# A change to a kernel

A Trainium2 kernel in raw Bass. Each change is traced through the code before it is run; then its result is given, and at the end why.

## The inputs

From the reference program:

~~~python
D_MODEL = 1024
BATCH = 1
SEQ = 512
DEPTH = 1
EPS = 1e-6
CHUNK = 128
SSD_INNER = D_MODEL
SSD_HEADDIM = 64
SSD_HEADS = SSD_INNER // SSD_HEADDIM
SSD_GROUPS = 2
SSD_STATE = 128
SSD_CONV = 4
SSD_CONV_DIM = SSD_INNER + 2 * SSD_GROUPS * SSD_STATE
LRU_WIDTH = D_MODEL
LRU_BLOCKS = 4
LRU_BLOCK = LRU_WIDTH // LRU_BLOCKS
LRU_CONV = 4
LRU_C = 8.0
RET_HEADS = 4
RET_QK_DIM = D_MODEL // (2 * RET_HEADS)
RET_V_DIM = D_MODEL // RET_HEADS
RET_WIDTH = RET_HEADS * RET_V_DIM
ROPE_BASE = 10000.0
FFN_DIM = 3 * D_MODEL
FFN_CONV = 3
N_BRANCHES = 3
IN_SPLITS = (SSD_INNER, SSD_CONV_DIM, SSD_HEADS, LRU_WIDTH, LRU_WIDTH,
             RET_HEADS * RET_QK_DIM, RET_HEADS * RET_QK_DIM, RET_WIDTH, RET_WIDTH,
             N_BRANCHES * D_MODEL)
IN_PROJ_DIM = sum(IN_SPLITS)
DEPTH_2 = 2
N_A_LAYERS = DEPTH_2 // 2
N_B_LAYERS = DEPTH_2 - N_A_LAYERS
D_FF = 2816
FFN_HALF = 0.5
MEM_TOKENS = 256
MEM_HEADS = 4
MEM_HEAD_DIM = 64
MEM_WIDTH = MEM_HEADS * MEM_HEAD_DIM
def setup_inputs(seed=0):
    out = dict(first_inputs(seed))
    for name, value in second_inputs(seed + 1).items():
        if name != "x":
            out[name + "_2"] = value
    return out
def setup_inputs(seed=0):
    import zlib
    import numpy as np
    out = dict(_drawn_inputs(seed))
    spreads = {}
    factors = {'ssd_conv_b': 2.708,
     'ssd_norm': 3.94,
     'lru_b_a': 8.0,
     'lru_b_i': 8.0,
     'norm_ffn': 2.726,
     'ffn_conv_b': 3.8,
     'mem_norm_g_2': 8.0,
     'g_mem_q_2': 8.0,
     'g_mem_k_2': 8.0,
     'g_q_lora_2': 8.0,
     'g_q_nope_2': 8.0,
     'g_q_rope_2': 8.0,
     'kv_norm_g_2': 8.0,
     'g_ckv_2': 8.0,
     'g_k_nope_2': 8.0,
     'g_k_rope_2': 8.0}
    for name, (base, spread) in spreads.items():
        noise = np.random.default_rng([zlib.crc32(name.encode()), seed]).standard_normal(out[name].shape)
        drawn = base * np.exp(spread * noise) if base else spread * noise
        out[name] = __import__('jax').numpy.asarray(drawn.astype(out[name].dtype))
    for name, factor in factors.items():
        out[name] = (out[name] * factor).astype(out[name].dtype)
    return out
~~~

## The kernel

This version passes the check below. Parts that the changes do not touch are left out, as marked.

~~~python
from contextlib import ExitStack
import numpy as np
import concourse.bass as bass
from concourse import mybir
F32 = mybir.dt.float32
F32R = mybir.dt.float32r
I32 = mybir.dt.int32
ALU = mybir.AluOpType
ACT = mybir.ActivationFunctionType
AX = mybir.AxisListType
P = 128
S = 512
D = 1024
DT = D // P
# ... lines 15 to 19 left out
AUX = 4
# ... lines 21 to 27 left out
MEM, MEM_HEADS, MEM_D = 256, 4, 64
MLA_HEADS, QK_DIM = 6, 192
# ... lines 30 to 48 left out
        self.n, self.t, self.s, self.panels, self.tiles, self.units = n, t, s, panels, tiles, units
def schedule():
    out, n, t, s = {}, 0, 0, 0
    for name, panels, tiles, units in STAGES:
# ... lines 53 to 55 left out
ST, PANELS = schedule()
# ... lines 57 to 76 left out
MEM1_PANEL, MEM1_TILE = (0, 1, 7, 8), (2, 3, 17, 18)
# ... lines 78 to 88 left out
    for rooted, (name, tiles, dim, cols, slots) in enumerate(SMALL_NORMS):
        n = SmallNorm()
        n.tiles, n.dim, n.cols, n.heads = tiles, dim, cols, P // dim if dim < P else 1
# ... lines 92 to 119 left out
class PairedHeads:
    def __init__(self, sems, pairs, chunks, u0, t0, keys, scale, probs, p_tok, stat, cat):
        (self.scored, self.max_ready, self.exp_done, self.prob_ready, self.pt_done, self.pt_copied, self.pv_done,
         self.pv_taken) = sems
        self.pairs, self.chunks, self.u0, self.t0, self.keys, self.scale = pairs, chunks, u0, t0, keys, scale
        self.probs, self.p_tok, self.stat, self.cat = probs, p_tok, stat, cat
# ... lines 126 to 145 left out
        self.sem, self.n, self.reg = sem, 0, None
# ... lines 147 to 156 left out
def build(nc, A, out):
    with ExitStack() as ctx:
        def sb(stack, name, shape, dt=F32):
            return stack.enter_context(nc.sbuf_tensor(name, shape, dt))
        def sem(name):
            return ctx.enter_context(nc.semaphore(name))
# ... lines 163 to 168 left out
        stage = sb(ctx, "stage", [P, 2, S])
        tmp = sb(ctx, "tmp", [P, 4, S])
        cpad = sb(ctx, "cpad", [P, 2, S + 4])
        acc = sb(ctx, "acc", [P, S])
# ... lines 173 to 178 left out
        with ExitStack() as one:
# ... lines 180 to 216 left out
            spare = sb(one, "spare", [P, 2, S])
# ... lines 218 to 222 left out
        with ExitStack() as two:
# ... lines 224 to 228 left out
            with ExitStack() as m:
                probs = sb(m, "probs", [P, 4, S])
                p_tok = sb(m, "p_tok", [P, 2, CH, S])
                qm = sb(m, "qm", [P, 2, S])
                with ExitStack() as a:
                    cat_hi = sb(a, "cat_hi", [P, DT, S], F32R)
                    cat_lo = sb(a, "cat_lo", [P, DT, S], F32R)
                    mem_x = sb(a, "mem_x", [P, DT, MEM])
                    mem_hi = sb(a, "mem_hi", [P, DT, MEM], F32R)
                    mem_lo = sb(a, "mem_lo", [P, DT, MEM], F32R)
                    mem_k = sb(a, "mem_k", [P, 2, MEM])
                    mem_v = sb(a, "mem_v", [P, 2, MEM])
                    mem_vt = sb(a, "mem_vt", [P, 2, MEM])
                with ExitStack() as a:
# ... lines 243 to 248 stand in the diff
                    with ExitStack() as b:
                        mem_x1 = sb(b, "mem_x1", [P, DT, MEM])
                    with ExitStack() as b:
                        q_rope = sb(b, "q_rope", [P, MLA_HEADS // 2, S])
                with ExitStack() as a:
                    mem_probs = sb(a, "mem_probs", [P, 2, S])
                    mem_p_tok = sb(a, "mem_p_tok", [P, 2, MEM // P, S])
        ps = ctx.enter_context(nc.psum_tensor("ps", [P, 8, S], F32))
# ... lines 257 to 262 stand in the diff
        grown = [grown2[:, 0], grown2[:, 1], cpad[:, 0, 4:], cpad[:, 1, 4:]]
        states = [[tmp[:, 0], tmp[:, 1]], [tmp[:, 2], tmp[:, 3]], [spare[:, 0], spare[:, 1]]]
        rope_in = [cpad[:, 0, 4:], cpad[:, 1, 4:], stage[:, 0], stage[:, 1]]
        rope2, angle, turns = cpad[:, :, 4:], ckv[:, 0], ckv[:, 1]
        ret_out = [[stage[:, 0], stage[:, 1]], [cpad[:, 0, 4:], cpad[:, 1, 4:]]]
# ... lines 268 to 275 stand in the diff
        h2_hi, h2_lo = mid_hi[:, H2:], mid_lo[:, H2:]
        class Joined:
            def __init__(self, first, last):
# ... lines 279 to 294 left out
        side_loaded = sem("side_loaded")
# ... lines 296 to 300 left out
        panel_done = sem("panel_done")
        drained = sem("drained")
# ... lines 303 to 305 left out
        acc_ready = sem("acc_ready")
# ... lines 307 to 309 left out
        h_ready = sem("h_ready")
        aux_done = sem("aux_done")
        aux_used = sem("aux_used")
# ... lines 313 to 336 left out
        ret_masked = sem("ret_masked")
        ret_done = sem("ret_done")
        lat_ready = sem("lat_ready")
# ... lines 340 to 345 stand in the diff
        def attention_sems(kind):
            return [sem(f"{kind}_scored"),
                    sem(f"{kind}_max_ready"),
# ... lines 349 to 354 left out
        mem_sems = attention_sems("mem")
        all_keys = lambda u: MEM
        mem_first = PairedHeads(mem_sems, MEM_HEADS // 2, 2, 0, 0, lambda q: MEM, MEM_D ** -0.5, probs, p_tok, 80,
                                lambda t: (cat_hi[:, CONV_T + t], cat_lo[:, CONV_T + t]))
        mla_sems = attention_sems("mla")
        mem_pairs = PairedHeads(mem_sems, MEM_HEADS // 2, 2, 2 * mem_first.steps, MEM_HEADS // 2, lambda q: MEM, MEM_D ** -0.5,
# ... lines 361 to 379 left out
        eps_col = small[:, 160:161]
        whole = [(5, 0), (6, 0), (7, 0), (6, WIDTH[1])]
        def bank(t):
            return ps[:, t % BANKS]
# ... lines 384 to 387 left out
        def vcol(name, c, i=None, step=0):
            return col(vec, VCOL[name] + c, i, step)
# ... lines 390 to 451 left out
        def _(pool):
# ... lines 453 to 466 left out
            pool.dma_start(rope_r[:], A["rope_r"]).then_inc(side_loaded, 16)
            pool.wait_ge(side_loaded, 16)
            pool.dma_start(tmp[:], A["ret_decay"]).then_inc(side_loaded, 16)
            pool.wait_ge(side_loaded, 32)
# ... lines 471 to 475 left out
            pool.dma_start(mem_x[:], A["mem"]).then_inc(side_loaded, 16)
            pool.wait_ge(side_loaded, 48)
            pool.dma_start(krope[:, 0].bitcast(I32), A["positions"].to_broadcast([P, S])).then_inc(side_loaded, 16)
            pool.wait_ge(side_loaded, 64)
# ... lines 480 to 483 left out
            pool.dma_start(mem_x1[:], A["mem"]).then_inc(side_loaded, 16)
            pool.wait_ge(side_loaded, 80)
            split_run("mla")
        @block.tensor
        def _(pe):
# ... lines 489 to 594 left out
            def memory_sum(value):
                pe.wait_ge(acc_ready, value)
                nc.tensor.matmul(aux_tile()[:, 0:MEM], ONES, acc[:, 0:MEM], start=True, stop=True).then_inc(aux_done, 1)
# ... lines 598 to 654 left out
            st, conv0 = ST["lru"], 0
# ... lines 656 to 675 left out
            def br1_tiles(first, last):
                st = ST["br1"]
                for j in range(first, last):
                    tile_part(st.n + j, st.t + j, br_hi, br_lo, 0, 1, KB,
                              ready=(posted, lambda k: ST["lru"].s + k + 1) if j == 0 else None)
# ... lines 681 to 702 left out
            pe.wait_ge(aux_used, turned)
# ... lines 704 to 764 left out
            pe.wait_ge(aux_used, aux[0])
# ... lines 766 to 786 left out
            for half in range(2):
                for part in range(4):
                    n = st.n + 4 * half + part
                    pe.wait_ge(lo_of(n), split_count(n))
                    for c in range(CH):
# ... lines 792 to 794 left out
                        for k in range(2):
                            cols = slice(S * k, S * k + S)
# ... lines 797 to 801 left out
                    mm.then_inc(panel_done, 1)
# ... lines 803 to 807 left out
            pe.wait_ge(aux_used, aux[0])
# ... lines 809 to 853 left out
            gemm("f1_in", h_hi, h_lo, new_x("wo"), after_first=late_sum)
            gemm("f1_out", mid1_hi, mid1_lo, (posted, lambda k: ST["f1_in"].s + k + 1), F1)
# ... lines 856 to 863 stand in the diff
                mm.then_inc(aux_done, 1)
            ffn("s0a", new_x("f1_out"), True)
            def conv_part(st, j, ready=None, middle=None):
                tile_part(st.n + j, st.t + j, h_hi, h_lo, 0, 1, KB, ready=ready, between=(KB // 2, middle) if middle else None)
            for j in range(6):
                conv_part(ST["conv0"], j, new_x("s0a_out") if j == 0 else None)
# ... lines 870 to 873 left out
            memory_sum(5)
            for j in range(3):
                conv_part(ST["conv1"], j)
            hs[0] += DT
            for j in range(4):
                tile_part(ST["mem0"].n + j, ST["mem0"].t + j, mem_hi, mem_lo, 0, 1, KB, ready=(h_ready, h_tile), cols=MEM)
# ... lines 880 to 886 stand in the diff
                if k:
                    pe.wait_ge(mem_first.exp_done, mem_first.count(k - 1, 1))
                else:
                    pe.wait_ge(aux_used, aux[0])
                memory_scores(mem_first, mem_k, k, FIRST_SCORES)
# ... lines 892 to 933 left out
            for g in range(3):
# ... lines 935 to 941 left out
                mm.then_inc(panel_done, 1)
# ... lines 943 to 948 left out
            def v_turned_tiles(first):
                for hd in range(first, first + 2):
                    t = st.t + V_TILE[hd]
                    bank_free(t)
                    pe.wait_ge(drained, ST["ukv"].t + 2 * hd + 2)
# ... lines 954 to 956 left out
            def mem1_gemm(j):
                tile_part(st.n + MEM1_PANEL[j], st.t + MEM1_TILE[j], mem1_hi, mem1_lo, 0, 1, KB, ready=(h_ready, h_tile),
                          cols=MEM)
            def uq_gemm(g):
# ... lines 961 to 968 left out
                mm.then_inc(panel_done, 1)
# ... lines 970 to 1036 left out
            def pair_values(at_step):
                a, k = STEPS[at_step]
                if a is mem_pairs and a.ends_pair(k):
                    memory_values_of(a, mem_v1, k, out_bank(a.pair(k)))
# ... lines 1041 to 1052 stand in the diff
            assert (last_norms - 4) % 4 == TURNED[0] - AUX
            pe.wait_ge(aux_used, last_norms - 2)
            for at_step, (a, k) in enumerate(STEPS):
                if at_step == 2:
                    pe.wait_ge(aux_used, last_norms)
# ... lines 1058 to 1067 left out
        def _(act):
            norms, aux = [0], [0]
            def split(n, i=None, step=0):
                if n >= PANELS:
                    return
                r = n % RAW
                act.wait_ge(w_loaded[r], at(16 * (n // RAW + 1), i, 4 * step))
                if n >= HL:
                    act.wait_ge(panel_done, at(n - HL + 1, i, step))
                nc.scalar.activation(w_hi[:, n % HL], raw[:, r], ACT.Copy).then_inc(hi_ready, 1)
            def drain(n, t, dst, i=None, step=0, tstep=0, func=ACT.Copy, rows=slice(0, P), cols=S, bias=0.0, scale=1.0, src=None):
                act.wait_ge(panel_done, at(n + 1, i, step))
                src = bank(t) if src is None else src
                nc.scalar.activation(dst, src[rows, 0:cols], func, bias=bias, scale=scale).then_inc(drained, 1)
# ... lines 1082 to 1085 left out
            def gemm(name, dst, func=ACT.Copy, parts=1, groups=None):
                st = ST[name]
                def body(i, o):
                    for b in range(4):
# ... lines 1090 to 1092 left out
                        if n < PANELS - 1 or i is not None:
                            drain(n, st.t + 4 * o + b, dst(4 * o + b, i), i, 4 * parts, 4, func)
# ... lines 1095 to 1107 left out
            def root(dim=D, cols=S, dst=rstd):
                act.wait_ge(ss_done, norms[0] + 1)
                nc.scalar.activation(dst[:, 0:cols], ps[:, AUX, 0:cols], ACT.Sqrt, bias=eps_col, scale=1.0 / dim)\
                    .then_inc(rms_done, 1)
                norms[0] += 1
            def round_squares(r, *tiles):
                for j, tile in enumerate(tiles):
                    nc.scalar.activation(square_slot[square_of(r, j)], tile, ACT.Square).then_inc(act_squared, 1)
            def round_root(r):
                aux[0] += 1
                act.wait_ge(aux_done, aux[0])
                nc.scalar.activation(rows_rstd[r % 2], ps[0:96, AUX + (aux[0] - 1) % 4], ACT.Sqrt, bias=eps_col[0:96],
                                     scale=1.0 / (P if by_head(r) else 64)).then_inc(rows_rooted, 1)
            def roots(*names):
                for name in names:
                    n = NORM[name]
                    aux[0] += 1
# ... lines 1125 to 1134 stand in the diff
                act.wait_ge(a.max_ready, a.count(k, side))
                if 2 * k + side >= slots:
                    act.wait_ge(a.pt_done, a.count(k, side) - slots)
                for e in range(a.chunks):
                    ins = nc.scalar.activation(a.prob(k, side)[:, w * e:w * e + w], src[:, w * e:w * e + w], ACT.Exp,
                                               bias=small[:, a.columns(k, side, 0, e)], scale=a.scale,
                                               accum_out=small[:, a.columns(k, side, 1, e)])
                ins.then_inc(a.exp_done, 1)
            def copy_turned(a, k, side, src):
                w = a.width(k)
                act.wait_ge(a.pt_done, a.count(k, side))
                nc.scalar.activation(a.p_tok[:, side, 0:w // P, a.queries(k)],
                                     src[:, 0:a.chunks * w].rearrange("p (c n) -> p c n", n=P * a.chunks), ACT.Copy)\
                    .then_inc(a.pt_copied, 1)
            act.wait_ge(w_loaded[0], 16)
            nc.scalar.activation(w_hi[:, 0, 0:HEAD], raw[:, 0, 0:HEAD], ACT.Copy).then_inc(head_hi, 1)
            act.wait_ge(gain_loaded, 16)
            for k in range(DT):
                act.wait_ge(x_loaded[k // 2], 16)
                nc.scalar.activation(u_hi[:, k], x[:, k], ACT.Copy, scale=vcol("norm_mix", k)).then_inc(u_cast, 1)
                if k == 0:
                    nc.scalar.activation(w_hi[:, 0, HEAD:], raw[:, 0, HEAD:], ACT.Copy).then_inc(hi_ready, 1)
            split(1)
            for k in range(DT):
                if k == DT // 2:
                    split(2)
                nc.scalar.activation(x_squares[k], x[:, k], ACT.Square).then_inc(act_squared, 1)
# ... lines 1162 to 1164 left out
            nc.scalar.activation(small[0:16, 8:9], vcol("ssd_a_log", 0)[0:16], ACT.Exp).then_inc(sp_exp, 1)
# ... lines 1166 to 1170 left out
            for j in range(DT):
# ... lines 1172 to 1174 left out
                nc.scalar.activation(xb_hi[:, j], xb[:, j], ACT.Copy).then_inc(xb_cast, 1)
                if j == DT - 1:
                    split(st.n + j + 1)
                if j == 1:
                    act.wait_ge(drained, st.t)
                if j:
                    drain(st.n + j - 1, st.t + j - 1, sg[:, j - 1], func=ACT.Sigmoid)
            drain(st.n + DT - 1, st.t + DT - 1, sg[:, DT - 1], func=ACT.Sigmoid)
# ... lines 1183 to 1186 left out
            for b in range(LRU_BLOCKS):
                n, t = st.n + 3 * b, st.t + 6 * b
                split(n + 2)
                for m in range(2):
# ... lines 1191 to 1193 left out
                    for g in range(2):
                        drain(n, t + 2 * m + g, tmp[:, m + 2 * g], func=ACT.Tanh, bias=half_bias[g][:, j:j + 1], scale=0.5,
                              src=lru_bank(b, 2 * m + g))
                    act.wait_ge(drained, t + 2 * m + 1)
                    nc.scalar.activation((acc, rstd)[m][:], tmp[:, m], ACT.Exp, bias=neg_rate[:, j:j + 1],
                                         scale=neg_rate[:, j:j + 1])
                    nc.scalar.activation(tmp[:, m], tmp[:, m], ACT.Tanh, bias=half_rate[:, j:j + 1],
                                         scale=half_rate[:, j:j + 1]).then_inc(lru_gate, 1)
                split(n + 3)
                for m in range(2):
                    act.wait_ge(lru_gate, 4 * b + m + 1)
                    nc.scalar.activation(spare[:, m], tmp[:, m], ACT.Sqrt, scale=0.25).then_inc(lru_gate, 1)
                for j in range(2):
                    drain(n + 1 + j, t + 4 + j, stage_slot(st.s + 2 * b + j), func=ACT.Gelu_apprx_tanh,
# ... lines 1208 to 1216 left out
            def xbc_body(i, o):
                for b in range(4):
                    c = 4 * o + b
                    split(st.n + c + 2, i, 4)
                    drain(st.n + c, st.t + c, pad_of(c, i), i, 4, 4)
# ... lines 1222 to 1228 left out
            drain(n, t, decay[0:16, 0], func=ACT.Identity, rows=slice(0, 16), bias=vcol("ssd_dt_bias", 0)[0:16])
# ... lines 1230 to 1233 left out
            for j in range(DT):
                if j:
                    split(st.n + j + 1)
                drain(st.n + j, st.t + j, stage_slot(st.s + j))
# ... lines 1238 to 1240 left out
            act.wait_ge(aux_used, aux[0] - DT)
            nc.scalar.activation(tok[:, 2:4], tok[:, 2:4], ACT.Exp).then_inc(tail_done, 1)
            act.wait_ge(posted, ST["br1"].s + DT)
            def gate_out(j):
                drain(st.n + j, st.t + (j if j < 2 else 2 * j - 1), sg[:, j])
            def pair_out(p):
                dst = stage_slot(st.s + p)
                act.wait_ge(y_done, 2 * p + 2)
                nc.scalar.activation(dst, bank(st.t + (2 + 2 * p if p < DT - 2 else DT + p)), ACT.Copy).then_inc(drained, 1)
            gate_out(0)
            for hd in range(SSD_HEADS):
# ... lines 1252 to 1254 left out
                for c in range(CH):
                    ins = nc.scalar.activation(decay[:, hd % 4, P * c:P * c + P], spread_bank(hd)[:, P * c:P * c + P], ACT.Relu,
                                               bias=acs_tok[:, 16 * c + hd:16 * c + hd + 1], scale=-1.0)
                ins.then_inc(fall_ready, 1)
                act.wait_ge(fall_ready, hd + 1)
                nc.scalar.activation(decay[:, hd % 4], decay[:, hd % 4], ACT.Exp, scale=-1.0).then_inc(decay_done, 1)
# ... lines 1261 to 1277 left out
            act.wait_ge(drained, st.t + st.tiles)
            st = ST["v"]
            def v_drains(half, first, last):
                for c in range(first, last):
                    if c < CH - 1:
                        act.wait_ge(v_done, 3 * half + c + 1)
                    else:
                        act.wait_ge(panel_done, st.n + 4 * half + 4)
                    nc.scalar.activation(v_tok[:, c, S * half:S * half + S], bank(st.t + 4 * half + c), ACT.Copy)\
                        .then_inc(drained, 1)
            def branch_gate(half):
                tiles = sg[:, 4 * half:4 * half + 4]
                nc.scalar.activation(tiles, tiles, ACT.Sigmoid).then_inc(gate0_ready, 1)
# ... lines 1291 to 1305 left out
            for j in range(DT):
# ... lines 1307 to 1311 left out
                drain(st.n + j, st.t + j, rope_in[j % 4])
            st = ST["ret"]
            def g_drain(j):
                k = st.n + g_panel(j)
                split(k + 1)
                drain(k, st.t + g_tile(j), sgl[:, j], func=ACT.Silu)
            def gate2_drain(c):
                k = st.n + gate2_panel(c)
                split(k + 1)
                drain(k, st.t + gate2_tile(c), qk[:, c // 2 + 4 * (c % 2)], func=ACT.Sigmoid)
            def ret_drains(hd):
# ... lines 1323 to 1325 left out
                for j in range(2):
                    act.wait_ge(ret_done, 2 * hd + j + 1)
                    nc.scalar.activation(ret_out[hd % 2][j], bank(st.t + ret_tile(hd, j)), ACT.Copy).then_inc(drained, 1)
# ... lines 1329 to 1363 left out
            def silus(name, first=None):
                gates(name, ACT.Silu, lambda c, i: act.wait_ge(drained, at(ST[name].t + 2 * c + 1, i, 4)), first)
# ... lines 1366 to 1368 left out
            def two_roots():
                act.wait_ge(ms_ready, 1)
                nc.scalar.activation(spare[:, 1], spare[:, 1], ACT.Sqrt).then_inc(rms_done, 1)
# ... lines 1372 to 1374 left out
            ffn("s0a", two_roots)
            for n in range(ST["conv0"].n, ST["mem0"].n):
# ... lines 1377 to 1392 stand in the diff
                split(ST["conv"].n + j + 1)
                if j == 1:
# ... lines 1395 to 1420 left out
            aux[0] += 1
            st = ST["ukv"]
# ... lines 1423 to 1428 stand in the diff
                    round_squares(1, *(k_nope[:, hd] for hd in range(3)))
                for m in range(4):
                    hd = 2 * g + m // 2
                    drain(st.n + g, st.t + 4 * g + m, (q_nope if m % 2 else k_nope)[:, hd])
            st = ST["uq"]
            def v_copies(first):
                for hd in range(first, first + 2):
                    act.wait_ge(v_turned, hd + 1)
                    nc.scalar.activation(v_mla[:, :, P * hd:P * hd + P],
                                         bank(st.t + V_TILE[hd]).rearrange("p (c n) -> p c n", n=P), ACT.Copy)\
                        .then_inc(drained, 1)
            def uq_drain(g):
                n = st.n + UQ_PANEL[g]
                split(n + 1)
                if g == 1:
                    act.wait_ge(h_ready, 5 * DT)
                for k in range(2 * g, min(2 * g + 2, 9)):
                    drain(n, st.t + UQ_TILE[k], q_rope[:, k - 2] if 2 <= k < 5 else q_nope[:, k if k < 2 else k - 3])
            def mem1_drain(j):
                n = st.n + MEM1_PANEL[j]
                split(n + 1)
                drain(n, st.t + MEM1_TILE[j], mem_k1[:, j] if j < 2 else mem_vt1[:, j - 2], cols=MEM)
            def drained_up_to(tile):
                act.wait_ge(drained, st.t + tile + 1)
            round_root(1)
            aux[0] += 3
            act.wait_ge(drained, st.t)
            round_squares(2, *(k_nope[:, hd] for hd in range(3, 6)))
# ... lines 1457 to 1463 stand in the diff
            uq_drain(0)
            v_copies(2)
# ... lines 1466 to 1469 left out
            drained_up_to(UQ_TILE[3])
            uq_drain(2)
            drained_up_to(UQ_TILE[4])
            round_squares(4, *(q_rope[:, j] for j in range(3)))
            uq_drain(4)
            drained_up_to(UQ_TILE[5])
# ... lines 1476 to 1479 left out
            drained_up_to(UQ_TILE[7])
# ... lines 1481 to 1498 left out
        def _(dve):
# ... lines 1500 to 1502 left out
            def done(ins):
                steps.up(ins)
                dve.wait_ge(dve_step, steps.value())
            def split(n, i=None, step=0):
                if n >= PANELS or split_by_pool(n):
                    return
                dve.wait_ge(hi_ready, at(n + 1, i, step))
                v.tensor_tensor(w_lo[:, n % HL], raw[:, n % RAW], w_hi[:, n % HL].bitcast(F32), ALU.subtract)\
                    .then_inc(lo_ready, 1)
            def halves(hi, lo, src, sem=None):
                done(v.tensor_copy(hi, src))
                ins = v.tensor_tensor(lo, src, hi.bitcast(F32), ALU.subtract)
                if sem is None:
                    done(ins)
                else:
                    ins.then_inc(sem, 1)
            def drained_tile(t, i=None, step=0):
                dve.wait_ge(drained, at(t + 1, i, step))
            def x_gemm(name, post, nsteps, parts=1, groups=None):
                st = ST[name]
                split(st.n + 1)
                def body(i, o):
                    for b in range(4):
# ... lines 1526 to 1530 left out
                        else:
                            dve.wait_ge(panel_done, PANELS)
# ... lines 1533 to 1552 left out
            def square_sum(src, final, cols=S, scratch=None):
                sq = (tmp[:, 3] if scratch is None else scratch)[:, 0:cols]
                done(v.tensor_tensor(sq, src, src, ALU.mult))
                ins = v.tensor_tensor(acc[:, 0:cols], acc[:, 0:cols], sq, ALU.add)
                if final is None:
                    done(ins)
                else:
                    ins.then_inc(final, 1)
            def clear_acc():
                done(v.memset(acc[:], 0.0))
# ... lines 1563 to 1566 left out
            def scaled(n, t, dst, i=None, step=0, scale=rstd[:]):
                dve.wait_ge(panel_done, at(n + 1, i, step))
                v.tensor_tensor(dst, bank(t), scale, ALU.mult).then_inc(drained, 1)
            def times_gain(hi, lo, src, gain, sem):
# ... lines 1571 to 1609 left out
            def squares(name, *tiles):
                n = NORM[name]
                for j, tile in enumerate(tiles):
                    v.tensor_tensor(tmp[:, n.slots[j], 0:n.cols], tile, tile, ALU.mult).then_inc(sq_ready, 1)
            def reciprocals(*names):
                for name in names:
# ... lines 1616 to 1618 left out
                    v.reciprocal(small[:, n.stats], small[:, n.stats]).then_inc(aux_used, 1)
# ... lines 1620 to 1641 left out
            def attended(a, tile, src):
                dve.wait_ge(a.pv_done, a.t0 + tile + 1)
                hi, lo = a.cat(tile)
# ... lines 1645 to 1705 left out
            drained_to = [acc[:], cpad[:, 0, 4:], cpad[:, 1, 4:], stage[:, 0], stage[:, 1], spare[:, 0], spare[:, 1], tmp[:, 0]]
# ... lines 1707 to 1896 left out
            def rope_first(i):
                a, b, dst = rope_in[2 * i % 4], rope_in[2 * i % 4 + 1], 4 * (i % 2) + 2 * (i // 2)
                dve.wait_ge(drained, ST["qk"].t + 2 * i + 2)
# ... lines 1900 to 1915 left out
            dve.wait_ge(side_loaded, 32)
# ... lines 1917 to 1931 left out
            def ret_squares(hd):
# ... lines 1933 to 1936 left out
                dve.wait_ge(acc_ready, hd + 1)
# ... lines 1938 to 2000 left out
            def unnormed(c, i):
# ... lines 2002 to 2007 left out
                v.tensor_tensor(spare[:, 0], spare[:, 0], z, ALU.add).then_inc(tile_squared, 1)
# ... lines 2009 to 2022 left out
            def last_normed(c, i):
                xt = pick(x, c, i, 4)
                done(v.scalar_tensor_tensor(out=xt, in0=xt, scalar=vcol("norm_final", c, i, 4), in1=rstd[:],
                                            op0=ALU.mult, op1=ALU.mult))
            def swiglu(name, first=None, scale=rstd[:], behind=None, cut=None):
# ... lines 2028 to 2032 left out
                repeat(dve, name, 4, two_halves(name, lambda n, t, c, g, i: scaled(n, t, g, i, 4, scale), mid,
                                                first, scale, behind), (steps, 4), first is not None, cut)
            def ffn(name, gain, first=reciprocal_root, scale=rstd[:], behind=None, cut=None, old=None):
# ... lines 2036 to 2058 stand in the diff
                              src[:, 0:MEM].rearrange("p (c n) -> p c n", n=P)).then_inc(aux_used, 1)
            def memory_gain(which, l):
                return [vcol(f"g_mem_{which}_2", l)]
            ffn("s0a", gain2(0, 1), two_roots, spare[:, 1], last_root, old=last_normed)
            gc, conv = tmp[:, 0], tmp[:, 1]
            def conv_part(st, j, part, head):
                p = 3 * (j - head) + part
                if p or st is not ST["conv0"]:
                    split(st.n + p + 1)
                if part == 0:
                    scaled(st.n + p, st.t + p, gc)
                    return
                scaled(st.n + p, st.t + p, stage[:, part - 1])
                drained_tile(st.t + p)
                if part == 1:
                    done(v.tensor_tensor(cpad[:, j % 2, 4:], gc, stage[:, 0], ALU.mult))
                    convolve(conv, cpad[:, j % 2], 3, lambda k, c, i, s: vcol("conv_w_2", CONV_T * k + c, i, s), None,
                             j, None, 0, None, 2)
                else:
                    done(v.tensor_tensor(conv, conv, stage[:, 1], ALU.mult))
                    halves(cat_hi[:, j], cat_lo[:, j], conv, posted)
            st = ST["conv0"]
# ... lines 2081 to 2110 stand in the diff
                        maxima(mem_first, j - 2, side, FIRST_SCORES[side])
                    for side in range(2):
                        probabilities(mem_first, j - 2, side)
                if j == 6:
                    attended(mem_first, 0, FIRST_OUT)
                conv_part(st, 3 + j // 3, j % 3, 3)
            attended(mem_first, 1, FIRST_OUT)
            clear_acc()
# ... lines 2119 to 2132 left out
            def rotary_tables(c):
                if c == 0:
                    dve.wait_ge(side_loaded, 64)
# ... lines 2136 to 2160 left out
            small_norm("ckv", [ckv[:, 0], ckv[:, 1]], [vcol("g_ckv_2", 0), vcol("g_ckv_2", 1)])
            small_norm("krope", [krope[:, 0]], [vcol("g_k_rope_2", 0)])
            small_results()
            for k in range(2):
                halves(lat_hi[:, k], lat_lo[:, k], ckv[:, k], lat_ready if k else None)
# ... lines 2166 to 2169 left out
            scaled(st.n + 3, st.t + 3, qm[:, 0])
            split(st.n + 5)
            reciprocals("cq")
# ... lines 2173 to 2180 stand in the diff
                halves(cq_hi[:, k], cq_lo[:, k], cq[:, k], lat_ready if k == 2 else None)
            def turn(tile):
                turned = aux_tile()
                done(v.tensor_tensor(turned, turned, rope2[:, 1], ALU.mult))
# ... lines 2185 to 2192 stand in the diff
            round_reciprocal(3)
            round_norms(*memory_gain("q", 1), qm[:, 0], qm[:, 1])
            round_norms(*memory_gain("k", 1), mem_k1_whole)
            dve.wait_ge(sin_done, 1)
            turn(krope[:, 0])
            round_reciprocal(4)
            round_norms(gr, *(q_rope[:, j] for j in range(3)))
# ... lines 2200 to 2205 stand in the diff
            def pair_outs(at_step):
# ... lines 2207 to 2217 stand in the diff
                    if at_step + 1 < len(STEPS):
                        pair_max(at_step + 1, side)
                if at_step < 2:
# ... lines 2221 to 2224 left out
            clear_acc()
# ... lines 2226 to 2238 left out
def wide(w, to=P):
# ... lines 2240 to 2242 left out
def weight_stream(I):
# ... lines 2244 to 2268 left out
    uq = I["w_uq_2"].reshape(-1, MLA_HEADS, QK_DIM)
    uq = np.concatenate([uq[:, :2, :P].reshape(-1, 2 * P), uq[:, :, P:].reshape(-1, MLA_HEADS * 64),
# ... lines 2271 to 2286 left out
    uq = [blocks_of([blk(uq, k, c) for c in range(2 * g, min(2 * g + 2, 9)) for k in range(3)]) for g in range(5)]
# ... lines 2288 to 2309 left out
def kernel(**inputs):
    from concourse import bacc
    from concourse.bass_utils import run_bass_kernel_spmd
    I = {k: np.asarray(a) for k, a in inputs.items()}
# ... lines 2314 to 2321 left out
    tiles = lambda a: a.reshape(a.shape[-2], DT, P).transpose(2, 1, 0)
# ... lines 2323 to 2333 left out
~~~

## The check

Each version is built for the chip and then run in the instruction-level simulator with its race detector on. The run must end, and the outputs must be finite and agree with the reference within bounds. A version can fail by a data race, a semaphore race, a deadlock, NaN or inf, wrong values, a read of memory that it has not written, or a refusal by the build. The simulator fills memory that was never written with NaN and refuses most reads of bytes that still belong to an earlier tile.

## Change 1, to the kernel above

~~~diff
--- before.py
+++ after.py
@@ -243,6 +243,7 @@
                     cq = sb(a, "cq", [P, 3, S])
                     lat_hi = sb(a, "lat_hi", [P, 2, S], F32R)
                     lat_lo = sb(a, "lat_lo", [P, 2, S], F32R)
+                    mem_k1 = sb(a, "mem_k1", [P, 2, MEM])
                     q_nope = sb(a, "q_nope", [P, MLA_HEADS, S])
                     k_nope = sb(a, "k_nope", [P, MLA_HEADS, S])
                     v_mla = sb(a, "v_mla", [P, CH, MLA_HEADS * P])
@@ -257,6 +258,7 @@
         square_slot = [tmp[:, j] for j in range(4)] + [stage[:, j] for j in range(2)] + [acc[:]]
         rows_rstd = [ckv[0:96, j] for j in range(2)]
         u_hi, u_lo = br_hi, br_lo
+        mem_squares = probs[:].rearrange("p a (b n) -> p (a b) n", n=MEM)
         half_rate, neg_rate, half_bias = small[:, 0:8], small[:, 64:72], (small[:, 48:56], small[:, 56:64])
         acs = acc[0:SSD_HEADS]
         dt_tok, acs_tok, tail, whole_chunk = (tok[:, k] for k in range(4))
@@ -268,8 +270,9 @@
         x_squares = [tmp[:, k] for k in range(4)] + [stage[:, k] for k in range(2)] + [acc[:], spare[:, 0]]
         by_token = lambda ap: ap.rearrange("p a (b n) -> p (a b) n", n=MEM)
         mem1_hi, mem1_lo = by_token(h_hi[:, 4:8]), by_token(h_lo[:, 4:8])
-        mem_k1, mem_v1 = (spare[:, j].rearrange("p (a n) -> p a n", n=MEM) for j in range(2))
-        mem_k_whole, mem_k1_whole = mem_k[:].rearrange("p a n -> p (a n)"), spare[:, 0]
+        mem_v1 = spare[:, 1].rearrange("p (a n) -> p a n", n=MEM)
+        mem_k_whole, mem_k1_whole = (k[:].rearrange("p a n -> p (a n)") for k in (mem_k, mem_k1))
+        mem_root = spare[:, 0, 0:MEM]
         mem_vt1 = rstd[:].rearrange("p (a n) -> p a n", n=MEM)
         cq_hi, cq_lo = h_hi[:, 0:3], h_lo[:, 0:3]
         H2 = F2 - DT
@@ -340,6 +343,9 @@
         sin_in = sem("sin_in")
         sin_done = sem("sin_done")
         rows_rooted = sem("rows_rooted")
+        mem_squared = sem("mem_squared")
+        mem_cast = sem("mem_cast")
+        mem_scaled = sem("mem_scaled")
         mem_rms = sem("mem_rms")
         act_squared = sem("act_squared")
         v_turned = sem("v_turned")
@@ -856,8 +862,8 @@
             def ffn(name, ready, two=False, h=(h_hi, h_lo), mid=(mid_hi, mid_lo)):
                 gemm(name + "_in", *h, ready, after_first=lambda: late_sum(two))
                 gemm(name + "_out", *mid, (posted, lambda k: ST[name + "_in"].s + k + 1), F2)
-            def memory_turned(drained_to, v_in, j):
-                pe.wait_ge(drained, drained_to)
+            def memory_turned(v_in, j, ready):
+                pe.wait_ge(*ready)
                 dst = aux_tile()
                 for c in range(MEM // P):
                     mm = nc.tensor.transpose(dst[:, P * c:P * c + P], v_in[:, j, P * c:P * c + P], IDENT)
@@ -880,7 +886,7 @@
             conv_part(ST["conv"], 0)
             round_sums(0)
             for j in range(2):
-                memory_turned(ST["mem0"].t + 3 + j, mem_vt, j)
+                memory_turned(mem_vt, j, (drained, ST["mem0"].t + 3 + j))
             conv_part(ST["conv"], 1)
             round_spread(0)
             def first_scores(k):
@@ -1041,12 +1047,12 @@
                 elif a.ends_pair(k):
                     mla_values_of(k)
             pe.wait_ge(drained, ST["wo1"].t)
-            memory_turned(st.t + MEM1_TILE[2] + 1, mem_vt1, 0)
             normalised(3)
             pair_scores(0)
             pair_scores(1)
             round_spread(6)
-            memory_turned(st.t + MEM1_TILE[3] + 1, mem_vt1, 1)
+            for j in range(2):
+                memory_turned(mem_vt1, j, (mem_scaled, 3 + j))
             for j in range(1, MLA_HEADS // 2):
                 turn(q_rope[:, j])
             last_norms = aux[0]
@@ -1125,10 +1131,14 @@
                     act.wait_ge(aux_done, aux[0])
                     nc.scalar.activation(small[:, n.stats], ps[:, AUX + (aux[0] - 1) % 4, 0:n.stats.stop - n.stats.start],
                                          ACT.Sqrt, bias=eps_col, scale=1.0 / n.dim).then_inc(small_rms, 1)
-            def memory_root(r):
+            def memory_hi(l, mem, hi):
+                for k in range(DT):
+                    nc.scalar.activation(hi[:, k], mem[:, k], ACT.Copy, scale=vcol("mem_norm_g_2", 8 * l + k))\
+                        .then_inc(mem_cast, 1)
+            def memory_root():
                 aux[0] += 1
                 act.wait_ge(aux_done, aux[0])
-                nc.scalar.activation(r[:, 0:MEM], ps[:, AUX + (aux[0] - 1) % 4, 0:MEM], ACT.Sqrt, bias=eps_col,
+                nc.scalar.activation(mem_root, ps[:, AUX + (aux[0] - 1) % 4, 0:MEM], ACT.Sqrt, bias=eps_col,
                                      scale=1.0 / D).then_inc(mem_rms, 1)
             def exponentials(a, k, side, src):
                 w, slots = a.width(k), a.probs.shape[1]
@@ -1377,16 +1387,15 @@
                 split(n + 1)
                 if n == ST["conv0"].n:
                     root()
+                if n == ST["conv0"].n + 2:
+                    act.wait_ge(side_loaded, 48)
+                    nc.scalar.activation(mem_squares, mem_x[:], ACT.Square).then_inc(mem_squared, 1)
+                if n == ST["conv0"].n + 3:
+                    memory_hi(0, mem_x, mem_hi)
                 if n == ST["conv1"].n:
-                    memory_root(spare[:, 0])
-            def memory(l, k, v_in):
-                st = ST[f"mem{l}"]
-                for j in range(4):
-                    split(st.n + j + 1)
-                    if j == 0:
-                        act.wait_ge(drained, st.t)
-                    drain(st.n + j, st.t + j, k[:, j] if j < 2 else v_in[:, j - 2], cols=MEM)
-            memory(0, mem_k, mem_vt)
+                    memory_root()
+            for j in range(4):
+                split(ST["mem0"].n + j + 1)
             act.wait_ge(drained, ST["mem0"].t + 2)
             round_squares(0, qm[:, 0], qm[:, 1], mem_k_whole)
             for j in range(ST["conv"].panels):
@@ -1423,6 +1432,9 @@
             for g in range(3):
                 split(st.n + g + 1)
                 if g == 0:
+                    act.wait_ge(side_loaded, 80)
+                    act.wait_ge(panel_done, st.n)
+                    memory_hi(1, mem_x1, mem1_hi)
                     act.wait_ge(drained, st.t)
                 if g == 2:
                     act.wait_ge(drained, st.t + 7)
@@ -1457,7 +1469,7 @@
             v_copies(0)
             mem1_drain(0)
             mem1_drain(1)
-            drained_up_to(MEM1_TILE[1])
+            act.wait_ge(mem_scaled, 2)
             round_squares(3, qm[:, 0], qm[:, 1], mem_k1_whole)
             round_root(2)
             aux[0] += 3
@@ -2036,23 +2048,28 @@
                 swiglu(name + "_in", first, scale, behind, cut)
                 clear_acc()
                 x_gemm(name + "_out", residual(0.5, name + "_out", gain, old=old), (3 if gain else 0) + bool(old), parts=3)
-            def memory_squares(loaded, mem, summed):
-                clear_acc()
-                dve.wait_ge(side_loaded, loaded)
-                for k in range(DT):
-                    square_sum(mem[:, k], acc_ready if k == DT - 1 else None, MEM, stage[:, 0])
-                dve.wait_ge(acc_ready, summed)
-            def memory_rms(r):
+            def memory_sum():
+                dve.wait_ge(mem_squared, 1)
+                v.tensor_reduce(acc[:, 0:MEM], mem_squares.rearrange("p k n -> p n k"), AX.X, ALU.add).then_inc(acc_ready, 1)
+            def memory_rms():
                 aux[0] += 1
                 dve.wait_ge(mem_rms, 1)
-                v.reciprocal(r[:, 0:MEM], r[:, 0:MEM]).then_inc(aux_used, 1)
+                v.reciprocal(mem_root, mem_root).then_inc(aux_used, 1)
                 dve.wait_ge(aux_used, aux[0])
-            def memory_input(l, mem, r, hi, lo, tiles):
+            def memory_lo(l, mem, hi, lo, tiles):
                 for k in tiles:
-                    h = acc[:, MEM * (k % 2):MEM * (k % 2) + MEM]
-                    done(v.scalar_tensor_tensor(out=h, in0=mem[:, k], scalar=vcol("mem_norm_g_2", 8 * l + k),
-                                                in1=r[:, 0:MEM], op0=ALU.mult, op1=ALU.mult))
-                    halves(hi[:, k], lo[:, k], h, h_ready)
+                    dve.wait_ge(mem_cast, 8 * l + k + 1)
+                    v.scalar_tensor_tensor(out=lo[:, k], in0=mem[:, k], scalar=vcol("mem_norm_g_2", 8 * l + k),
+                                           in1=hi[:, k].bitcast(F32), op0=ALU.mult, op1=ALU.subtract).then_inc(h_ready, 1)
+            def memory_drain(j):
+                st = ST["mem0"]
+                dve.wait_ge(panel_done, st.n + j + 1)
+                dst = mem_k[:, j] if j < 2 else mem_vt[:, j - 2]
+                v.tensor_tensor(dst, bank(st.t + j)[:, 0:MEM], mem_root, ALU.mult).then_inc(drained, 1)
+            def memory_scaled(j):
+                dve.wait_ge(drained, ST["uq"].t + MEM1_TILE[j] + 1)
+                tile = mem_k1[:, j] if j < 2 else mem_vt1[:, j - 2]
+                v.tensor_tensor(tile, tile, mem_root, ALU.mult).then_inc(mem_scaled, 1)
             def memory_values(v_by_token, j):
                 src = aux_tile()
                 v.tensor_copy(v_by_token[:, :, P * j:P * j + P],
@@ -2081,30 +2098,31 @@
             reciprocal_root()
             for part in range(3):
                 conv_part(st, 0, part, 0)
-            memory_squares(48, mem_x, 5)
+            memory_sum()
             for part in range(3):
                 conv_part(st, 1, part, 0)
-            r = spare[:, 0]
             for j in range(2):
                 split(ST["qm0"].n + j + 1)
                 scaled(ST["qm0"].n + j, ST["qm0"].t + j, qm[:, j])
-            memory_rms(r)
-            memory_input(0, mem_x, r, mem_hi, mem_lo, range(0, 4))
+            memory_rms()
+            memory_lo(0, mem_x, mem_hi, mem_lo, range(0, 4))
             conv_part(ST["conv1"], 2, 0, 2)
-            memory_input(0, mem_x, r, mem_hi, mem_lo, range(4, 8))
+            memory_lo(0, mem_x, mem_hi, mem_lo, range(4, 8))
             conv_part(ST["conv1"], 2, 1, 2)
             split(ST["mem0"].n + 1)
             conv_part(ST["conv1"], 2, 2, 2)
+            memory_drain(0)
             for j in range(1, 4):
                 split(ST["mem0"].n + j + 1)
+                memory_drain(j)
             st = ST["conv"]
             conv_part(st, 3, 0, 3)
             round_reciprocal(0)
             for j in range(2):
                 memory_values(mem_v, j)
-            conv_part(st, 3, 1, 3)
             round_norms(*memory_gain("q", 0), qm[:, 0], qm[:, 1])
             round_norms(*memory_gain("k", 0), mem_k_whole)
+            conv_part(st, 3, 1, 3)
             for j in range(2, 9):
                 if j < 6:
                     for side in range(2):
@@ -2173,8 +2191,7 @@
             scaled(st.n + 4, st.t + 4, qm[:, 1])
             split(ST["ukv"].n + 1)
             dve.wait_ge(panel_done, st.n + 5)
-            dve.wait_ge(side_loaded, 80)
-            memory_input(1, mem_x1, spare[:, 0], mem1_hi, mem1_lo, range(0, 4))
+            memory_lo(1, mem_x1, mem1_hi, mem1_lo, range(0, 4))
             small_norm("cq", [cq[:, k] for k in range(3)], [vcol("g_q_lora_2", k) for k in range(3)])
             small_results()
             for k in range(3):
@@ -2185,8 +2202,10 @@
                 done(v.tensor_tensor(tile, tile, rope2[:, 0], ALU.mult))
                 v.tensor_tensor(tile, tile, turned, ALU.add).then_inc(aux_used, 1)
             gk, gq, gr = vcol("g_k_nope_2", 0), vcol("g_q_nope_2", 0), vcol("g_q_rope_2", 0)
-            memory_input(1, mem_x1, spare[:, 0], mem1_hi, mem1_lo, range(4, 8))
+            memory_lo(1, mem_x1, mem1_hi, mem1_lo, range(4, 8))
             round_reciprocal(1)
+            for j in range(2):
+                memory_scaled(j)
             round_norms(gk, *(k_nope[:, hd] for hd in range(3)))
             round_reciprocal(2)
             round_norms(gk, *(k_nope[:, hd] for hd in range(3, 6)))
@@ -2200,6 +2219,7 @@
             round_reciprocal(5)
             turn(q_rope[:, 0])
             round_norms(gq, *(q_nope[:, hd] for hd in range(3)))
+            memory_scaled(2)
             round_reciprocal(6)
             def pair_max(at_step, side):
                 maxima(*STEPS[at_step], side, score_bank(at_step, side))
@@ -2207,11 +2227,12 @@
                 a, k = STEPS[at_step]
                 for tile in out_tiles(a, k) if a.ends_pair(k) else ():
                     attended(a, tile, out_bank(tile))
-            memory_values(mem_v1, 0)
             pair_max(0, 0)
             pair_max(0, 1)
+            memory_scaled(3)
             round_norms(gq, *(q_nope[:, hd] for hd in range(3, 6)))
-            memory_values(mem_v1, 1)
+            for j in range(2):
+                memory_values(mem_v1, j)
             for at_step in range(len(STEPS)):
                 for side in range(2):
                     probabilities(*STEPS[at_step], side)
~~~

### Trace

1. Hunks in order.
 - SBUF: new `mem_k1` [P,2,256] (2 KiB) between `lat_lo` and `q_nope`.
 - Alias `mem_squares` over `probs`.
 - `mem_k1` leaves `spare[:, 0]`; `mem_root = spare[:, 0, 0:MEM]`.
 - Semaphores `mem_squared`, `mem_cast`, `mem_scaled`.
 - PE: `memory_turned` takes its wait as an argument; layer 1's two transposes both go after `round_spread(6)`.
 - ACT: `memory_hi`, fixed-destination `memory_root`, squares and casts in the conv0 loop; mem0 drains removed; `memory_hi(1, ...)` at ukv g=0; `wait mem_scaled 2`.
 - DVE: `memory_sum` by one reduce, `memory_lo`, `memory_drain`, `memory_scaled`; `conv_part(st, 3, 1, 3)` moves behind the round 0 norms; `memory_values(mem_v1, 0)` moves behind the last `q_nope` norms.

2. Space, in KiB from the start of the inner stack. First `a`: cat_hi 0-16, cat_lo 16-32, mem_x 32-40, mem_hi 40-48, mem_lo 48-56, mem_k 56-58, mem_v 58-60, mem_vt 60-62. Second `a`, new: cq 0-6, lat_hi 6-10, lat_lo 10-14, mem_k1 14-16, q_nope 16-28, k_nope 28-40, v_mla 40-52, then mem_x1 52-60 or q_rope 52-58. The peak stays 62, so nothing grows into `spare`. Third `a`: mem_probs 0-4, mem_p_tok 4-12. It does not reach mem_k1 at 14, so the memory keys survive layer 1's attention.

3. Does the shift create a new overlap? mem_x1 was 50-58, over mem_lo and mem_k. It is now 52-60, so it also covers mem_v, read by PE in the first memory values. The DMA into mem_x1 follows `pool.wait_ge(side_loaded, 64)` and the left-out lines 480 to 483. If their wait covers only the last use of mem_k, the DMA races the mem_v reads. If it covers the end of layer 0's mixing, it does not. The deciding lines are left out; this stays open.

4. q_rope over mem_x1: `uq_drain(1)` first does `act.wait_ge(h_ready, 5 * DT)`. `memory_lo` increments `h_ready` once per tile, as `halves` did, so the count holds. Its wait on `mem_cast` also puts the ACT reads behind it.

5. Squares. At conv0.n+2, ACT waits `side_loaded` 48 and writes probs viewed as [P,8,256] from mem_x [P,8,256]. DVE waits `mem_squared` 1 and reduces the `p n k` view over X into acc[:, 0:256], fp32. No clear is needed because the reduce overwrites. PE `memory_sum(5)` reads only 0:MEM after `acc_ready` 5, and the count is still one increment. The earlier acc reader, the root sum, is behind `reciprocal_root()`. The next `clear_acc()` comes long after DVE waited on `mem_rms`. The first exponentials into probs wait on `max_ready`, a later DVE result.

6. Could ACT's wait for side_loaded 48 block the loader? DVE waited there after the same three conv0 parts in the old code, and ACT has already split conv0.n+3. No printed loader dependency lies beyond that. Lines 471 to 475 are left out.

7. Halves for l=0: `memory_hi` makes hi = g*mem in F32R with a [P,1] scale. The form matches ACT's `out = func(scale*in+bias)`. DVE waits `mem_cast` 1..8, then lo = mem*g - hi with both tensor inputs in SBUF from partition 0. For l=1 the waits are 9..16 and ACT has then issued eight more casts. Every byte is written before its read.

8. mem1_hi is h_hi[:, 4:8]. ACT waits `panel_done` ukv.n, so earlier PE reads of h_hi are complete. DVE writes mem1_lo after `panel_done` st.n+5. `reciprocals("cq")` precedes that on DVE.

9. mem0 drains. `memory_drain(0)` needs panel mem0.n, whose lo half comes from Pool, since DVE's `split` returns for a panel that is `split_by_pool`. For j=1, split mem0.n+2 precedes the wait for panel mem0.n+1, whose lo half exists. For j=3, split conv.n precedes the wait for mem0.n+4 panels. DVE increments `drained` before and after in tile order, so ACT's removed `wait drained st.t` leaves no mixed incrementer here. PE's waits mem0.t+3 and +4 mean mem_vt tiles 0 and 1. The PSUM read has one PSUM input only; mem_root is SBUF and was awaited through `aux_used`.

10. Does moving `conv_part(st, 3, 1, 3)` starve PE? PE runs conv panel 1, then `round_spread(0)`. Panel 1's lo half is split by Pool, not by a `conv_part` of DVE. The spread therefore does not need the moved part. Aux order on PE is sum, turned, turned, spread x3; on DVE it is reciprocal, values, values, norms x3. They match.

11. Scaling is linear: k = r*(W(g*mem)). In layer 0, `mem_root` multiplies the drain before the squares. In layer 1, `memory_scaled(0)` waits uq.t+3 and (1) waits uq.t+4, then ACT squares mem_k1 only after `mem_scaled` 2. Does anything overwrite mem_root meanwhile? The old code kept live data in spare[:, 0] over this span as r and then mem_k1, and no printed line writes it. mem_v1 is spare[:, 1].

12. Deadlock at `memory_scaled(1)`: DVE waits for mem1_drain(1) before the first k_nope norms. Could PE need those norms before mem1_gemm(1)? `round_spread(2)` needs ACT's `round_root(2)`, which stands after mem1_drain(1), so it cannot come first. The sum of round 2 reuses the slot of sum 1, four tiles back, released by `round_reciprocal(1)`, which precedes the scaling. That closes the slot cycle; any explicit wait in lines 970 to 1036 is unseen.

13. `memory_scaled(2)` waits uq.t+18 after the round 5 norms. PE's `drained` wait for wo1.t precedes spread 6, so the panel needs nothing later from DVE. `memory_scaled(3)` follows `pair_max(0, 1)`, whose scores PE issues before the transposes.

14. Last aux order. PE: spread 6 x3, turned x2, turn x2. DVE: norms x3, values x2, then the turns. Total 7, as before, so `last_norms`, its assert and ACT's totals hold, and `last_norms - 2` still covers values and norms. PE's `mem_scaled` 3, 4 name vt tiles 0, 1. `normalised(3)` now runs with one aux tile fewer counted. If its left-out body is relative to `aux[0]`, its wait is weaker; if 3 names a round, nothing changes. Open.

15. Weighing: on the printed lines every new read has a writer and a wait. The riskiest access is the mem_x1 DMA, now over mem_v, guarded only by unseen pool lines; next is `normalised(3)`. Either would be a data race. The riskiest visible access is the new wait of DVE on mem1 drains, closed by `round_root(2)` standing after `mem1_drain(1)`. The forecast is a pass, with a data race as the main alternative.

Verdict before the run: it passes the check (chance of passing: 70 in 100).

### Result

The version passed the check. It also gave the right result on a Trainium2 chip.

## Why change 1 passed

A near version read memory that it had not written, or went out of bounds:

~~~text
RuntimeError: Attempt to read data for sbuf tensor mem_k1 (id: 69) accessed memory that's potentially conflicting with
  - mem_p_tok (line 160, 
~~~

From that version to this one:

~~~diff
--- before.py
+++ after.py
@@ -242,7 +242,7 @@
                 with ExitStack() as a:
                     cq = sb(a, "cq", [P, 3, S])
-                    mem_k1 = sb(a, "mem_k1", [P, 2, MEM])
                     lat_hi = sb(a, "lat_hi", [P, 2, S], F32R)
                     lat_lo = sb(a, "lat_lo", [P, 2, S], F32R)
+                    mem_k1 = sb(a, "mem_k1", [P, 2, MEM])
                     q_nope = sb(a, "q_nope", [P, MLA_HEADS, S])
                     k_nope = sb(a, "k_nope", [P, MLA_HEADS, S])
~~~

The easiest place to break was the home of `mem_k1`. It used to live in `spare[:, 0]`, outside these stacks. Now it sits in the stack that also holds `cq`, and that stack closes before the next one allocates `mem_probs` and `mem_p_tok` from the same base.

In KiB from that base, `mem_probs` [P, 2, 512] takes 0 to 4 and `mem_p_tok` [P, 2, 2, 512] takes 4 to 12. Layer 1's memory attention uses these while `mem_k1` still holds its keys.

This version orders the tiles `cq` 0-6, `lat_hi` 6-10, `lat_lo` 10-14, `mem_k1` 14-16, so only `cq`, `lat_hi` and part of `lat_lo` lie beneath. The keys start 2 KiB above the end of `mem_p_tok`.

The near version declared `mem_k1` right after `cq`, at 6-8, inside `mem_p_tok`. Its message names exactly that pair, `mem_k1` and `mem_p_tok`. The refused read is likely the score matmul or another late read of the keys; the message names no instruction.

The deciding rule comes from the code's nested stacks and the message: bytes of a closed stack are handed out again, so a tile read later must lie clear of the successors in use.

In the kernel before the change, the keys were in `spare`, which is allocated in the stack `one`, a sibling of `two` and not a scope around it. They did not lie in the low bytes that `mem_probs` and `mem_p_tok` take.

The trace in hindsight. The forecast was right. Step 2 decided it: it laid out both stacks, put `mem_p_tok` at 4-12 and `mem_k1` at 14-16, and concluded that the keys survive. That is the separation the near version lacked. Step 3 rested on left-out pool lines for the `mem_x1` load, and step 14 on the left-out body of `normalised(3)`; the race detector found nothing there in this run, which settles both for the simulator. Steps 6 and 12 also leaned on left-out lines, for the loader and for possible waits in PE; the run ended, so no deadlock follows from them.

To carry over. When a value moves from a buffer elsewhere into a scoped stack whose bytes are reused, add up the offsets of that stack and of the one allocated after it, and check that the value's last read does not fall on bytes the successor is using.
